# A change to a kernel

A Trainium2 kernel in Tile. Each change is traced through the code before it is run; then its result is given, and at the end why.

## The inputs

From the reference program:

~~~python
D_MODEL = 1024
BATCH = 1
SEQ = 256
DEPTH = 2
BRANCH_WIDTH = 512
N_BRANCHES = 3
SWA_Q_HEADS = 8
SWA_KV_HEADS = 2
SWA_GROUP = SWA_Q_HEADS // SWA_KV_HEADS
SWA_HEAD_DIM = BRANCH_WIDTH // SWA_Q_HEADS
WINDOW = 128
N_BUCKETS = 32
MAX_DISTANCE = 128
CONV_CHANNELS = BRANCH_WIDTH
CONV_WIDTH = 31
MLA_HEADS = 8
MLA_Q_RANK = 256
MLA_KV_RANK = 128
MLA_NOPE_DIM = 64
MLA_ROPE_DIM = 32
MLA_V_DIM = BRANCH_WIDTH // MLA_HEADS
ROPE_THETA = 10000.0
Q_BLOCK = 128
D_FF = 4 * D_MODEL
EPS = 1e-6
NEG_INF = -1e30
IN_SPLIT_SIZES = (
    SWA_Q_HEADS * SWA_HEAD_DIM,
    SWA_KV_HEADS * SWA_HEAD_DIM,
    SWA_KV_HEADS * SWA_HEAD_DIM,
    2 * CONV_CHANNELS,
    MLA_Q_RANK,
    MLA_KV_RANK,
    MLA_ROPE_DIM,
    N_BRANCHES * D_MODEL,
)
IN_COLS = sum(IN_SPLIT_SIZES)
IN_SPLIT_POINTS = tuple(sum(IN_SPLIT_SIZES[: i + 1]) for i in range(len(IN_SPLIT_SIZES) - 1))
GRID_W = 64
CTX_LEN = 256
RET_HEADS = 4
RET_DK = 128
RET_DV = 128
RET_CHUNK = 128
NA_HEADS = 8
def setup_inputs(seed=0):
    out = dict(first_inputs(seed))
    for name, value in second_inputs(seed + 1).items():
        if name != "x":
            out[name + "_2"] = value
    return out
def setup_inputs(seed=0):
    import zlib
    import numpy as np
    out = dict(_drawn_inputs(seed))
    spreads = {}
    factors = {'swa_sinks': 7.705,
     'g_q_norm': 8.0,
     'g_kv_norm': 4.817,
     'b_dw': 2.871,
     'b_conv_ln': 5.753,
     'ctx_2': 3.421,
     'b_mod_2': 5.042,
     'ab_log_decay_2': 28.64,
     'ab_rpb_2': 64.0,
     'pool_scale_2': 5.812,
     'moe_b_r1_2': 40.706,
     'moe_b_r2_2': 46.406}
    for name, (base, spread) in spreads.items():
        noise = np.random.default_rng([zlib.crc32(name.encode()), seed]).standard_normal(out[name].shape)
        drawn = base * np.exp(spread * noise) if base else spread * noise
        out[name] = jnp.asarray(drawn.astype(out[name].dtype))
    for name, factor in factors.items():
        out[name] = (out[name] * factor).astype(out[name].dtype)
    return out
~~~

## The kernel

This version passes the check below. Parts that the changes do not touch are left out, as marked.

~~~python
import math
from contextlib import ExitStack
import numpy as np
import concourse.bass as bass
import concourse.tile as tile
from concourse import mybir
F32 = mybir.dt.float32
F32R = mybir.dt.float32r
BF16 = mybir.dt.bfloat16
U32 = mybir.dt.uint32
I32 = mybir.dt.int32
AF = mybir.ActivationFunctionType
# ... lines 13 to 43 left out
def consts_k():
    return [("ident", np.eye(128)), ("ones", np.ones((128, 128)))]
# ... lines 46 to 52 left out
def pack(items):
    off, parts, o = {}, [], 0
    for n, a in items:
# ... lines 56 to 58 left out
        parts.append(a.astype(np.float32) if a.dtype != np.float32 else a)
# ... lines 60 to 97 left out
def consts_m():
# ... lines 99 to 103 left out
    ws = np.clip(q - 8, 0, 48)[:, None]
    ok = (k[None, :] >= ws) & (k[None, :] < ws + 16)
# ... lines 106 to 113 left out
def pool_bands():
    s = np.arange(256)[:, None]
    bands = []
    for w in (2, 4, 8, 16):
        lo, hi, r = pool_counts(w)
        m = np.where((s >= lo) & (s < hi), r, 0.0) - (s == np.arange(256))
        bands.append(np.stack([m[:128, :136], m[128:, 120:]]))
# ... lines 121 to 141 left out
                                                     np.asarray(i["moe_b_r2_2"])[l].reshape(-1)])) for l in range(2)], 1)),
    ]
PB_W = [("modsel", 8), ("cvec", 16), ("bmod", 96), ("lng", 32), ("lnb", 32), ("ldec", 8), ("psc", 8), ("br", 80)]
def host_b(i):
    out = {}
    out["wmod"] = np.ascontiguousarray(i["w_mod_2"])
    out["pB"] = pack(params_b(i))[1]
    out["cB"] = pack(consts_b())[1]
    out["cM"] = pack(consts_m())[1]
    out["ctxT"] = np.ascontiguousarray(np.asarray(i["ctx_2"])[0].T.reshape(8, 128, 256).transpose(1, 0, 2))
    out["wab"] = chunks(np.asarray(i["ab_w_in_2"])[0])
    out["wabo"] = chunks(np.asarray(i["ab_w_out_2"])[0])
    rpb = np.asarray(i["ab_rpb_2"])[0]
    w1 = np.asarray(i["moe_w_r1_2"])
    w2 = np.asarray(i["moe_w_r2_2"]).transpose(0, 2, 1, 3).reshape(2, D, 32)
    w = np.concatenate([w1, np.zeros_like(w1), w2], -1)
    out["wr"] = np.ascontiguousarray(w.reshape(2, 8, 128, 40).transpose(2, 0, 1, 3)).reshape(128, -1)
    out["lnout"] = np.stack([np.asarray(i["ln_g_2"])[1, 1], np.asarray(i["ln_b_2"])[1, 1]])
    out["cC"] = pack(consts_c())[1]
    out["cP"] = pack(pool_bands())[1]
    pw = np.asarray(i["pool_w_2"])[0]
    out["poolw"] = np.ascontiguousarray(pw.reshape(4, 2, 128, 256).transpose(2, 0, 1, 3)).reshape(128, 2048)
    out["wg"] = np.ascontiguousarray(i["moe_w_gate_2"])
    out["wu"] = np.ascontiguousarray(i["moe_w_up_2"])
    out["wdn2"] = np.ascontiguousarray(i["moe_w_down_2"])
    rpb = np.pad(rpb, ((0, 0), (0, 0), (48, 48)))
    rpb = np.stack([rpb[:, 7 - r:11 - r] for r in range(4)])
    out["rpb"] = np.ascontiguousarray(np.broadcast_to(rpb[:, :, :, None, :], (4, 8, 4, 64, 127)))
    return out
def params_a(i):
    return [
        ("gmix", cols128(i["g_mix"])),
        ("gmlp", cols128(i["g_mlp"])),
        ("gfin", cols128(i["g_final"])),
        ("sink", bcast(i["swa_sinks"])),
        ("gq", cols128(i["g_q_norm"])),
        ("gkv", cols128(i["g_kv_norm"])),
        ("taps", np.moveaxis(np.asarray(i["w_dw"]).reshape(2, 31, 4, 128), (3, 0, 2, 1), (0, 1, 2, 3))),
        ("bdw", cols128(i["b_dw"])),
        ("gcl", cols128(i["g_conv_ln"])),
        ("bcl", cols128(i["b_conv_ln"])),
    ]
PA_W = [("gmix", 16), ("gmlp", 16), ("gfin", 8), ("sink", 16), ("gq", 4), ("gkv", 2), ("taps", 248),
        ("bdw", 8), ("gcl", 8), ("bcl", 8)]
def host_a(i):
    w_in = np.asarray(i["w_in"])
    qs, ks, vs, us = w_in[:, :, :512], w_in[:, :, 512:640], w_in[:, :, 640:768], w_in[:, :, 768:1792]
    cq, ckv, kpe, gts = w_in[:, :, 1792:2048], w_in[:, :, 2048:2176], w_in[:, :, 2176:2208], w_in[:, :, 2208:]
    L = 2
    qp = qs.reshape(L, D, 2, 4, 64).transpose(0, 1, 3, 2, 4).reshape(L, D, 512)
    kpes = np.concatenate([kpe[..., 16:], kpe[..., :16]], -1)
    g1 = np.concatenate([ks, vs, ckv, kpe, kpe, kpes, kpes], -1)
    full = np.concatenate([us, g1, qp, gts], -1)
    out = {}
    out["win"] = np.stack([chunks(full[l]) for l in range(L)])
    out["wcq"] = np.ascontiguousarray(cq.reshape(L, 8, 128, 256).transpose(0, 2, 1, 3)).reshape(L, 128, 2048)
    wq = np.asarray(i["w_q_up"]).reshape(L, 2, 128, 8, 96)
    pe = wq[..., 64:]
    wq = np.concatenate([wq[..., :64], pe, pe[..., 16:], pe[..., :16]], -1)
    out["wqu"] = np.ascontiguousarray(wq.transpose(0, 2, 1, 3, 4)).reshape(L, 128, 2048)
    wkv = np.asarray(i["w_kv_up"]).reshape(L, 128, 8, 128)
    out["wkv"] = np.ascontiguousarray(np.concatenate(
        [wkv[..., :64].reshape(L, 128, 512), wkv[..., 64:].reshape(L, 128, 512)], -1))
    wb = np.asarray(i["w_branch"])
    wb0 = wb[:, 0].reshape(L, 2, 4, 64, D).transpose(0, 2, 1, 3, 4).reshape(L, 1, 512, D)
    wb = np.concatenate([wb0, wb[:, 1:]], 1)
    out["wbr"] = np.stack([np.concatenate([chunks(wb[l, n])[:, 0] for n in range(3)], 0) for l in range(L)])
    out["wout"] = np.stack([chunks(np.asarray(i["w_out"])[l]) for l in range(L)])
    wup = np.asarray(i["w_up"]).reshape(L, D, 8, 128, 4).transpose(0, 1, 2, 4, 3).reshape(L, D, 4096)
    out["wup"] = np.stack([chunks(wup[l]) for l in range(L)])
    out["wdn"] = np.ascontiguousarray(i["w_down"])
    out["xT"] = np.ascontiguousarray(np.asarray(i["x"])[0].T.reshape(8, 128, 256).transpose(1, 0, 2))
    out["pos"] = np.ascontiguousarray(np.asarray(i["positions"]).reshape(1, 256))
    out["pA"] = pack(params_a(i))[1]
    out["cA"] = pack(consts_a())[1]
    rel = np.asarray(i["rel_bias"])
    bcol = (np.arange(128) % 32)[:, None]
    gsel = np.arange(128)[:, None] // 32 == np.arange(4)[None, :]
    out["relc"] = pack([("rel", np.concatenate([rel] * 4, 0)), ("bcol", bcol), ("gsel", gsel)])[1]
    out["relc"] = np.ascontiguousarray(np.pad(out["relc"], ((0, 0), (0, 1))))
    out["cK"] = pack(consts_k())[1]
    out["cS"] = pack(swa_mask())[1]
    return out
NMW = 16
NAW = 8
class K:
    def __init__(self, tc, ctx, t, dbg=None):
        self.tc, self.nc, self.t, self.ctx = tc, tc.nc, t, ctx
        self.dbg = dbg or {}
    def dump(self, name, ap):
        if name in self.dbg:
            self.nc.sync.dma_start(self.dbg[name], ap)
    def pool(self, st, name, bufs=1, **kw):
        return st.enter_context(self.tc.tile_pool(name=name, bufs=bufs, reuse_waits="tile", **kw))
    def const(self, pool, items, name, key, eng=None):
        off, a = pack(items)
        c = pool.tile([128, a.shape[1]], F32, name=name)
        (eng or self.nc.scalar).dma_start(c, self.t[key])
        return lambda n: c[:, off[n][0]:off[n][0] + off[n][1]]
    def split(self, raw):
        nc = self.nc
        hi = self.whp.tile([128, 2048], F32R, name="wh")
        nc.scalar.copy(hi, raw)
        lo = self.wlp.tile([128, 2048], F32R, name="wl")
        nc.vector.tensor_sub(lo, raw, hi.bitcast(F32))
        return hi, lo
    def load_w(self, src, split=True):
        raw = self.wp.tile([128, 2048], F32, name="w")
        self.nc.sync.dma_start(raw, src)
        return self.split(raw) if split else raw
    def mm3(self, ps, wh, wl, xh, xl, start, stop):
        nc = self.nc
        nc.tensor.matmul(ps, wh, xh, start=start, stop=False, skip_group_check=True)
        nc.tensor.matmul(ps, wh, xl, start=False, stop=False, skip_group_check=True)
        nc.tensor.matmul(ps, wl, xh, start=False, stop=stop, skip_group_check=True)
    def mmt(self):
        return self.pmm.tile([128, 2, 256], F32, name="mm")
    def smt(self):
        return self.psm.tile([128, 512], F32, name="sm")
    @staticmethod
    def through(gen):
        while True:
            try:
                next(gen)
            except StopIteration as e:
                return e.value
    def proj(self, *a, **kw):
        return self.through(self.gproj(*a, **kw))
    def rows_proj(self, *a, **kw):
        return self.through(self.grows(*a, **kw))
    def gproj(self, srcs, x, blocks=4, width=512, kh=4, banks=None, k0=0, last=True):
        banks = banks or [self.mmt() for _ in range(blocks // 2)]
        for s, src in enumerate(srcs):
            wh, wl = self.load_w(src)
            wh = wh.rearrange("p (k c) -> p k c", c=width)
            wl = wl.rearrange("p (k c) -> p k c", c=width)
            for b in range(blocks):
                for k in range(kh):
                    kk = s * kh + k
                    cs = slice(b * 128, b * 128 + 128)
                    self.mm3(banks[b // 2][:, b % 2, :], wh[:, k, cs], wl[:, k, cs], x(0, kk), x(1, kk),
                             start=(k0 + kk == 0 and b % 2 == 0), stop=(last and kk == len(srcs) * kh - 1))
            yield
        return banks
    def grows(self, srcs, x):
        nc = self.nc
        banks = [self.mmt().rearrange("p a b -> p (a b)") for _ in range(2)]
        for s, src in enumerate(srcs):
            wh, wl = self.load_w(src)
            wh = wh.rearrange("p (k c) -> p k c", c=512)
            wl = wl.rearrange("p (k c) -> p k c", c=512)
            for b in range(2):
                tk = slice(b * 128, b * 128 + 128)
                for k in range(4):
                    kk = s * 4 + k
                    for n, (a, w) in enumerate(((0, wh), (0, wl), (1, wh))):
                        nc.tensor.matmul(banks[b], x(a, kk)[:, tk], w[:, k, :], start=(kk == 0 and n == 0),
                                         stop=(kk == 7 and n == 2), skip_group_check=True)
            yield
        return banks
    @staticmethod
    def b2(r, n=2):
        return r[:, None, :].to_broadcast([128, n, 256])
    def split_to(self, src, scale=None, hi=None, lo=None):
        nc = self.nc
        if scale is None:
# ... lines 308 to 312 left out
    def rsqrt(self, y, v, w, iters=3):
        nc = self.nc
        a = self.sp.tile([128, w], F32, name=f"rsq{w}")
        nc.vector.tensor_single_scalar(a.bitcast(I32), v.bitcast(I32), 1, op=ALU.logical_shift_right)
        nc.vector.tensor_scalar(y.bitcast(I32), a.bitcast(I32), -1, 0x5F3759DF, op0=ALU.mult, op1=ALU.add)
        for _ in range(iters):
# ... lines 319 to 322 left out
    def s256(self, name, bufs=1):
        return self.sp.tile([128, 256], F32, name=name, bufs=bufs)
    def setup(self):
# ... lines 326 to 334 left out
        self.ident, self.ones = ck("ident"), ck("ones")
    def open_ab(self):
# ... lines 337 to 341 left out
        self.sp = self.pool(st, "sp", 1)
# ... lines 343 to 357 left out
    def rope_tables(self):
# ... lines 359 to 362 left out
        pi = self.ring("ropep", (128, 256), I32)
        nc.scalar.dma_start(pi, self.t["pos"].broadcast_to([128, 256]))
        ws = self.ring("ropew", (128, 3, 256))
        pf, a, k = ws[:, 0, :], ws[:, 1, :], ws[:, 2, :]
# ... lines 367 to 384 left out
    def t5_bias(self):
# ... lines 386 to 388 left out
        pq = tp.tile([128, 2], I32, name="pq")
        nc.gpsimd.dma_start(pq, t["pos"].rearrange("o (b q) -> q (o b)", b=2), allow_slow_non_contiguous=True)
        pk = tp.tile([128, 256], I32, name="pk")
# ... lines 392 to 414 left out
        for i in range(3):
# ... lines 416 to 422 left out
            parts.append(bd.rearrange("p g h -> p (g h)"))
# ... lines 424 to 459 left out
        ps = self.smt()
# ... lines 461 to 471 left out
    def layer_a(self, l):
# ... lines 473 to 484 left out
        for banks, dst in zip(bu, (ua, ug)):
            for b, ps in enumerate(banks):
# ... lines 487 to 495 left out
        ps = self.smt()
        vr = self.sp.tile([128, 2, 128], F32, name="vr")
        for b in range(2):
            nc.tensor.transpose(ps[:, b * 128:(b + 1) * 128], vT[:, b * 128:(b + 1) * 128], self.ident)
# ... lines 500 to 508 left out
        ps = self.proj([t["wcq"][l]], xg, blocks=2, width=256, kh=8)[0]
# ... lines 510 to 512 left out
        for b, ps in enumerate(banks):
# ... lines 514 to 519 left out
        def gate(i):
            banks = self.proj([win[l, 4 + i, h] for h in range(2)], xg)
            g = self.a4("gate", *(("z", 2) if i < 2 else ("gate", 3)))
            for b, ps in enumerate(banks):
# ... lines 524 to 539 left out
        def branch(n):
            y = ys[n]
            for c in range(2):
                banks = self.proj([t["wbr"][l, 2 * n + c]], lambda part, k: y[part][:, k, :])
                g = gates[2 * n + c]
                for b, ps in enumerate(banks):
# ... lines 546 to 557 left out
        for _ in mods:
# ... lines 559 to 563 left out
        for c in range(2):
            banks = self.proj([t["wout"][l, c, h] for h in range(2)], lambda part, k: (zh, zl)[part][:, k, :])
            for b, ps in enumerate(banks):
# ... lines 567 to 583 left out
    def attend(self, qk, nkeys, scale, bias, sink, pv):
        nc = self.nc
        per = 512 // nkeys
        sm8 = lambda n: self.sp.tile([128, 8], F32, name=n, bufs=2)
        mx, nm, den, rd, es = sm8("mx"), sm8("nm"), sm8("den"), sm8("rd"), sm8("es")
        for g in range(2):
# ... lines 590 to 614 left out
            for kt in range(nkeys // 128):
                ps = self.smt()
                for i in range(4):
                    nc.tensor.transpose(ps[:, i * 128:(i + 1) * 128], pt[:, i, kt * 128:(kt + 1) * 128], self.ident)
                sb = self.ptp.tile([128, 4, 128], F32, name="PT")
                nc.scalar.copy(sb.rearrange("p a b -> p (a b)"), ps)
                sbs.append(sb)
# ... lines 622 to 624 left out
    def swa(self, l, qT, kT, vr):
# ... lines 626 to 628 left out
        for blk in range(2):
# ... lines 630 to 635 left out
            def pv(g, sbs):
                for kt, sb in enumerate(sbs):
# ... lines 638 to 654 left out
        ps = self.smt()
# ... lines 656 to 692 left out
    def mla(self, l):
# ... lines 694 to 696 left out
        for blk in range(2):
# ... lines 698 to 702 left out
            def pv(g, sbs):
                for i in range(4):
                    h = 4 * g + i
                    for kt, sb in enumerate(sbs):
# ... lines 707 to 730 left out
        ps = self.smt()
# ... lines 732 to 738 left out
        ps = self.smt()
# ... lines 740 to 754 left out
    def mlp(self, l):
        nc, t = self.nc, self.t
        xg = self.rms_in("gmlp", l)
        acc = [self.smt() for _ in range(3)] + [self.pmd.tile([128, 512], F32, name="md")]
        def up(g):
            banks = self.proj([t["wup"][l, g, h] for h in range(2)], xg)
            hh, hl = self.ytile("hh"), self.ytile("hl")
            for b, ps in enumerate(banks):
# ... lines 763 to 780 left out
        ps = self.mmt()
# ... lines 782 to 799 left out
    def mod_setup(self):
        nc = self.nc
        cv = self.PB("cvec")
        sg = self.sp.tile([128, 16], F32, name="csg")
# ... lines 804 to 810 left out
    def mods(self, i):
        nc = self.nc
        w = self.t["wmod"][i].rearrange("(p k) c -> p k c", k=8)
        for g in range(3):
            ps = self.pmod.tile([128, 512], F32, name="mod")
            for k in range(8):
                wt = self.load_w(w[:, k, g * 2048:(g + 1) * 2048], split=False)
                for n in range(4):
                    nc.tensor.matmul(ps[n * 32:(n + 1) * 32, :], self.sc32[:, k, :], wt[:, n * 512:(n + 1) * 512],
# ... lines 820 to 845 left out
    def decay_tables(self):
        nc = self.nc
        lg = self.lg = self.pb.tile([128, 8], F32, name="lg")
        s8 = lambda n: self.sp.tile([128, 8], F32, name=n)
# ... lines 850 to 892 left out
    def ctx_part(self):
# ... lines 894 to 901 left out
        for b, ps in enumerate(self.rows_proj(src(0), x)):
            nc.vector.tensor_copy(kc[:, b, :], ps)
        for b, ps in enumerate(self.rows_proj(src(1), x)):
            nc.vector.tensor_copy(vc[:, b, :], ps)
        wd = self.sp.tile([128, 2, 2, 4], F32, name="cdec")
# ... lines 907 to 924 left out
        for b, ps in enumerate(self.proj(src(2), x)):
            nc.vector.tensor_copy(self.nkc[:, 2 * b:2 * b + 2, :], ps)
        self.nvc = self.pbn.tile([128, 2, 512], F32, name="nvc")
        for b, ps in enumerate(self.rows_proj(src(3), x)):
            nc.vector.tensor_copy(self.nvc[:, b, :], ps)
    def rope_x(self, banks, dst, tab):
        nc = self.nc
        c, s = self.CB(tab + "c"), self.CB(tab + "s")
        for b, ps in enumerate(banks):
# ... lines 934 to 939 left out
    def mixer(self):
# ... lines 941 to 949 left out
        for b, ps in enumerate(self.proj(src(6), x)):
            nc.vector.tensor_copy(nqT[:, 2 * b:2 * b + 2, :], ps)
        nkT = self.n4("nkT")
        for b, ps in enumerate(self.proj(src(2), x)):
            nc.vector.tensor_copy(nkT[:, 2 * b:2 * b + 2, :], ps)
        nv = self.n4("nv", (128, 2, 512))
        for b, ps in enumerate(self.rows_proj(src(3), x)):
# ... lines 957 to 960 left out
        def g_ret():
            rq, rk = self.n4("rq"), self.n4("rk")
            rv, rg = self.n4("rv", (128, 2, 512)), self.n4("rg", (128, 2, 512))
            self.rope_x((yield from self.gproj(src(4), x)), rq, "q")
            self.rope_x((yield from self.gproj(src(0), x)), rk, "k")
            for b, ps in enumerate((yield from self.grows(src(1), x))):
                nc.vector.tensor_copy(rv[:, b, :], ps)
            for b, ps in enumerate((yield from self.grows(src(5), x))):
# ... lines 969 to 971 left out
            args.extend((rq, rk, rv, rg))
# ... lines 973 to 989 left out
    def affines(self):
# ... lines 991 to 993 left out
        for i, j, m, o in ((0, 0, 0, 24), (0, 1, 1, 0), (1, 0, 1, 24)):
# ... lines 995 to 1001 left out
            t = (self.cp if j else self.sp).tile([128, 2, 8], F32, name=f"mod{i}{j}")
# ... lines 1003 to 1006 left out
    def route_prep(self, l):
        nc = self.nc
        ab, W = self.mod1[l, 0], self.wr[:, l]
        ps = self.smt()
# ... lines 1011 to 1015 left out
        ps = self.smt()
# ... lines 1017 to 1019 left out
        ps = self.smt()
        nc.tensor.transpose(ps[0:16, 0:128], ab.rearrange("p a k -> p (a k)"), self.ident)
# ... lines 1022 to 1027 left out
    def rows(self, halves=(0, 1)):
# ... lines 1029 to 1031 left out
        st = self.sp.tile([128, 2, 2, 6], F32, name="bnst")
        mv = self.sp.tile([128, 2, 2], F32, name="bnmv")
        for n, c in enumerate(halves):
            for b in range(2):
# ... lines 1036 to 1039 left out
                for k in range(4):
                    nc.tensor.transpose(ps[:, k * 128:(k + 1) * 128], self.xT[:, c * 4 + k, b * 128:(b + 1) * 128], self.ident)
# ... lines 1042 to 1045 left out
        v, r, nm = (self.sp.tile([128, 2], F32, name=x) for x in ("rowv", "rowr", "rown"))
# ... lines 1047 to 1050 left out
    def spread(self, ps, cols):
        for b in range(2):
            self.nc.tensor.matmul(ps[:, b * 128:(b + 1) * 128], cols[:, b:b + 1].to_broadcast([128, 128]), self.ident,
                                  start=True, stop=True)
        return self.b2(ps)
    def state(self, i, j, mu, r, ps, order=(0, 1, 2, 3)):
# ... lines 1057 to 1064 left out
    def final(self, out):
        nc = self.nc
        V = nc.vector
        banks, mu, r, _ = self.rows()
# ... lines 1069 to 1075 left out
    def na(self, nqT, nkT, nv):
# ... lines 1077 to 1079 left out
        s8 = lambda n: self.sp.tile([128, 8], F32, name=n, bufs=2)
        stat = [[s8(n) for n in ("den", "mx", "nm", "rd")] for _ in range(2)]
# ... lines 1082 to 1099 left out
        def back(u):
# ... lines 1101 to 1106 left out
            for kt in range(4):
                nc.tensor.transpose(pt[:, kt * 128:(kt + 1) * 128], P[:, kt * 128:(kt + 1) * 128], self.ident)
# ... lines 1109 to 1125 left out
    def retention(self, rq, rk, rv, rg):
# ... lines 1127 to 1141 left out
        def back(h):
            att, qd = parts.pop(h)
            for b in range(2):
                tk = slice(b * 128, (b + 1) * 128)
                out = ops[b][:, h * 128:(h + 1) * 128]
                for j in range(2):
                    nc.tensor.matmul(out, att[:, j, tk], rv[:, j, h * 128:(h + 1) * 128], start=(j == 0), stop=False,
# ... lines 1149 to 1158 left out
        mu, va, r = (self.sp.tile([128, 8], F32, name=n) for n in ("gmu", "gva", "gr"))
# ... lines 1160 to 1173 left out
        for b in range(2):
            ps = self.smt().rearrange("p (a b) -> p a b", a=4)
            for h in range(4):
                nc.tensor.transpose(ps[:, h, :], o[:, b, h * 128:(h + 1) * 128], self.ident)
# ... lines 1178 to 1180 left out
    def pool_prep(self):
# ... lines 1182 to 1191 left out
        self.pls2 = self.sp.tile([128, 8], F32, name="pls2")
        nc.vector.tensor_mul(self.pls2, self.PB("psc"), self.mc[1][:, 16:24])
    def pool_mixer(self):
# ... lines 1195 to 1204 left out
        def window(g):
# ... lines 1206 to 1211 left out
            zs[g] = self.hdp.tile([128, 2, 256], F32, name="plz", tag="hT" if g % 2 else "hd")
# ... lines 1213 to 1231 left out
    def moe(self, l, halves=(0, 1)):
# ... lines 1233 to 1236 left out
        sm = lambda name, n, dt=F32: self.sp.tile([128, 2, n], dt, name=name)
# ... lines 1238 to 1240 left out
        for n, c in enumerate(halves):
# ... lines 1242 to 1244 left out
        lT = self.sp.tile([40, 256], F32, name="lT")
# ... lines 1246 to 1248 left out
        for b in range(2):
            nc.tensor.transpose(psl[:, b * 40:b * 40 + 40], lT[:, b * 128:(b + 1) * 128], self.ident[0:40, 0:40])
# ... lines 1251 to 1254 left out
        for b in range(2):
            V.scalar_tensor_tensor(lgt[:, b], psl[:, b * 40:b * 40 + 40], r[:, b:b + 1], nr[:, b], op0=ALU.mult, op1=ALU.add)
        tr = self.trp.tile([128, 2, 1024], F32, name="tr")
        for c in halves:
            for b in range(2):
                nc.scalar.activation(tr[:, b].rearrange("p (k a) -> p k a", k=8)[:, :, c * 64:(c + 1) * 64],
                                     banks[b][c].rearrange("p (a k) -> p k a", k=8), AF.Identity, bias=nm[:, b:b + 1],
                                     scale=r[:, b:b + 1])
        def top(x, n, name):
            m8, i8, ix = sm(name + "m", 8), sm(name + "i", 8, U32), sm(name + "x", n)
            for b in range(2):
                V.max(m8[:, b], x[:, b])
                V.max_index(i8[:, b], m8[:, b], x[:, b])
            V.tensor_copy(ix, i8[:, :, 0:n])
            return m8, ix
        gm, gi = top(lgt[:, :, 0:8], 1, "g")
        off, le = sm("off", 4), sm("le", 32)
        for b in range(2):
            V.tensor_scalar(off[:, b], iota[:, 0:4], gi[:, b], -1.0e38, op0=ALU.not_equal, op1=ALU.mult)
        for b in range(2):
            V.tensor_tensor(le[:, b].rearrange("p (g e) -> p g e", g=4), lgt[:, b, 8:40].rearrange("p (g e) -> p g e", g=4),
                            off[:, b, :, None].to_broadcast([128, 4, 8]), op=ALU.add)
        em, ei = top(le, 2, "e")
        A, o2 = sm("selA", 32, BF16), sm("o2", 32)
        for b in range(2):
            V.tensor_scalar(o2[:, b], iota[:, 0:32], ei[:, b, 1:2], None, op0=ALU.is_equal)
        for b in range(2):
            V.scalar_tensor_tensor(A[:, b], iota[:, 0:32], ei[:, b, 0:1], o2[:, b], op0=ALU.is_equal, op1=ALU.add)
        ps = self.smt()
        nc.tensor.matmul(ps[:, 0:64], self.trib, A.rearrange("p b e -> p (b e)"), start=True, stop=False, skip_group_check=True)
        nc.tensor.matmul(ps[:, 32:64], self.oneb, A[:, 0], start=False, stop=True, skip_group_check=True)
        pos = sm("pos", 32)
        V.tensor_scalar(pos, A, -1.0, 1000.0, op0=ALU.add, op1=ALU.mult)
        V.tensor_add(pos, pos, ps[:, 0:64].rearrange("p (b e) -> p b e", b=2))
        dms = [None] * 16
        def dispatch(p):
            d = self.dmp.tile([128, 2, 2, 64], F32, name="Dm")
            V.tensor_tensor(d, CC("iota")[:, None, None, 0:64].to_broadcast([128, 2, 2, 64]),
                            pos[:, :, 2 * p:2 * p + 2, None].to_broadcast([128, 2, 2, 64]), op=ALU.is_equal)
            dms[p] = d.rearrange("p b e s -> p b (e s)")
        xsel, sct, wsl = [None] * 16, [None] * 16, [None] * 16
        def gather(p):
            dispatch(p)
            xsel[p] = self.xsp.tile([128, 8, 128], F32, name="xs")
        def gather_half(p, h):
            ps = self.pmod.tile([128, 4, 128], F32, name="mod") if h else self.mmt().rearrange("p a b -> p (a b)").rearrange(
                "p (k s) -> p k s", k=4)
            for k in range(4):
                kk = h * 4 + k
                for b in range(2):
                    nc.tensor.matmul(ps[:, k, :], tr[:, b, kk * 128:(kk + 1) * 128], dms[p][:, b], start=(b == 0),
                                     stop=(b == 1))
            ab = self.mod2[l]
            for k in range(4):
                kk = h * 4 + k
                if k % 2:
                    nc.scalar.activation(xsel[p][:, kk, :], ps[:, k, :], AF.Identity, bias=ab[:, 1, kk:kk + 1],
                                         scale=ab[:, 0, kk:kk + 1])
                else:
                    V.tensor_scalar(xsel[p][:, kk, :], ps[:, k, :], ab[:, 0, kk:kk + 1], ab[:, 1, kk:kk + 1], op0=ALU.mult,
                                    op1=ALU.add)
        def scatter(p):
            d = dms[p]
            ps = self.pmod.tile([128, 2, 256], F32, name="mod")
            for b in range(2):
                nc.tensor.transpose(ps[:, 0, b * 128:(b + 1) * 128], d[:, b], self.ident)
            for b in range(2):
                nc.tensor.matmul(ps[:, 1, 0:2], d[:, b], comb[:, b, 2 * p:2 * p + 2], start=(b == 0), stop=(b == 1),
                                 skip_group_check=True)
            s = self.scp.tile([128, 256], F32R, name="sct")
            w = self.scp.tile([128, 1], F32, name="wsl")
            V.tensor_copy(s, ps[:, 0, :])
            V.tensor_copy(w[0:64], ps[0:64, 1, 0:1])
            V.tensor_copy(w[64:128], ps[64:128, 1, 1:2])
            sct[p], wsl[p] = s, w
        wts = self.wts
        def gateup(p):
            x = xsel[p]
            outs = []
            for j in range(2):
                ps = flat(self.mmt())
                for k in range(8):
                    for e in range(2):
                        nc.tensor.matmul(ps[e * 64:(e + 1) * 64, :], x[:, k, e * 64:(e + 1) * 64],
                                         wts[l, p][j][e][k // 4][:, (k % 4) * 512:(k % 4 + 1) * 512], start=(k == 0),
                                         stop=(k == 7), skip_group_check=True)
                outs.append(ps)
            g, u = outs
            th = self.hdp.tile([128, 512], F32, name="th")
            hd = self.hdp.tile([128, 512], F32, name="hd")
            nc.scalar.activation(th, g, AF.Tanh, scale=0.5)
            V.scalar_tensor_tensor(th, th, 1.0, g, op0=ALU.add, op1=ALU.mult)
            V.scalar_tensor_tensor(hd.rearrange("p (k a) -> p a k", k=4), th.rearrange("p (a k) -> p a k", k=4), 0.5,
                                   u.rearrange("p (a k) -> p a k", k=4), op0=ALU.mult, op1=ALU.mult)
            return hd
        gather(0)
        gather_half(0, 0)
        gather_half(0, 1)
        hd = gateup(0)
        ge, gs, w1, w2 = sm("ge", 4), sm("gs", 1), sm("w1", 1), sm("w2", 1)
        V.tensor_sub(ge, lgt[:, :, 0:4], bc(gm[:, :, 0:1], 4))
        nc.scalar.activation(ge, ge, AF.Exp)
        V.tensor_reduce(gs, ge, axis=AX.X, op=ALU.add)
        V.reciprocal(gs, gs)
        V.tensor_sub(w2, em[:, :, 1:2], em[:, :, 0:1])
        nc.scalar.activation(w2, w2, AF.Exp)
        V.tensor_scalar(w1, w2, 1.0, None, op0=ALU.add)
        V.reciprocal(w1, w1)
        V.tensor_mul(w1, w1, gs)
        V.tensor_mul(w2, w2, w1)
        comb = sm("comb", 32)
        for b in range(2):
            V.tensor_scalar(comb[:, b], iota[:, 0:32], ei[:, b, 0:1], w1[:, b], op0=ALU.is_equal, op1=ALU.mult)
        V.tensor_mul(o2, o2, bc(w2, 32))
        V.tensor_add(comb, comb, o2)
        scatter(0)
        self.state(l, 0, mu, r, self.pmod.tile([128, 2, 256], F32, name="mod"))
        ps = self.smt()
        nc.tensor.matmul(ps[:, 0:32], self.oneb, A[:, 0], start=True, stop=False)
        nc.tensor.matmul(ps[:, 0:32], self.oneb, A[:, 1], start=False, stop=True)
        ov = sm("ov", 32)
        V.scalar_tensor_tensor(ov, pos, 63.5, comb, op0=ALU.is_ge, op1=ALU.mult)
        cnt = self.sp.tile([128, 1], F32, name="cnt")
# ... lines 1378 to 1384 stand in the diff
        def down(p, hd):
            ps = flat(self.mmt())
            for k in range(4):
                nc.tensor.transpose(ps[:, k * 128:(k + 1) * 128], hd[:, k * 128:(k + 1) * 128], self.ident)
            hT = self.hdp.tile([128, 4, 128], F32, name="hT")
            nc.scalar.copy(hT.rearrange("p a b -> p (a b)"), ps)
            if p < 15:
                gather_half(p + 1, 1)
            for half in range(2):
                ps = flat(self.mmt())
                for k in range(4):
                    for e in range(2):
                        o = k * 512 if p == 15 else (k % 2) * 1024 + half * 512
                        w = wts[l, p][2][e][half if p == 15 else k // 2]
                        nc.tensor.matmul(ps[e * 64:(e + 1) * 64, :], hT[:, k, e * 64:(e + 1) * 64], w[:, o:o + 512],
                                         start=(k == 0), stop=(k == 3), skip_group_check=True)
                yh = self.yp.tile([128, 512], F32R, name="yh")
                yl = self.yp.tile([128, 512], F32R, name="yl")
                self.split_to(ps, wsl[p], hi=yh, lo=yl)
                for d in range(4):
                    dd = half * 4 + d
                    cs = slice(d * 128, (d + 1) * 128)
                    o = acc[dd // 2][:, dd % 2, :]
                    nc.tensor.matmul(o, yh[:, cs], sct[p], start=(p == 0 and dd % 2 == 0), stop=False, skip_group_check=True)
                    nc.tensor.matmul(o, yl[:, cs], sct[p], start=False, stop=(p == 15), skip_group_check=True)
        for p in range(16):
            if p < 15:
                self.loads(l, p + 1)
            elif l == 0:
                self.loads(1, 0)
            if p:
                hd = gateup(p)
                scatter(p)
            if p < 15:
                gather(p + 1)
                gather_half(p + 1, 0)
            down(p, hd)
            if p == 2 and l == 0:
                self.pool_prep()
            if p == 5:
                rv = nc.values_load(cnti[0:1, 0:1], min_val=0, max_val=256)
                with tc.If(rv > 64):
                    self.overflow(l, ov, cnts, tr)
            if p == 14 and l == 1:
                self.gb = self.trp.tile([128, 2, 1024], F32, name="gb", tag="tr")
                nc.scalar.dma_start(self.gb, t["lnout"][None].broadcast_to([128, 2, 1024]))
        for k in range(8):
            V.scalar_tensor_tensor(self.xT[:, k, :], acc[k // 2][:, k % 2, :], m[:, 40 + k:41 + k], self.xT[:, k, :],
                                   op0=ALU.mult, op1=ALU.add)
    def loads(self, l, p):
        t = self.t
        ws = []
# ... lines 1437 to 1449 stand in the diff
        st = self.smw = ExitStack()
        self.mwp = self.pool(st, "mwp", 1, side="right")
        self.wts, self.nmw = {}, 0
    def open_c(self):
        st = self.sc = ExitStack()
        pc = self.pc = self.pool(st, "pc")
        self.CC = self.const(pc, consts_c(), "cc", "cC", self.nc.gpsimd)
        self.trib, self.oneb = (pc.tile([128, 128], BF16, name=n) for n in ("trib", "oneb"))
        self.nc.vector.tensor_copy(self.trib, self.CC("tri"))
        self.nc.vector.tensor_copy(self.oneb, self.ones)
        self.xsp = self.pool(st, "xsp", 2)
        self.trp = self.pool(st, "trp", 1)
        self.dmp = self.pool(st, "dmp", 3)
        self.scp = self.pool(st, "scp", 3)
        self.hdp = self.pool(st, "hdp", 1)
        self.yp = self.pool(st, "yp", 2)
        self.sp = self.pool(st, "sp3", 1)
        if NMW > 12:
            self.mwq = self.pool(self.smw, "mwq", 1, side="right")
    def overflow(self, l, ov, cnts, tr):
        nc, t, tc = self.nc, self.t, self.tc
        V = nc.vector
        m = self.mc[l]
        flat = lambda ps: ps.rearrange("p a b -> p (a b)")
        ps = flat(self.mmt())
        for b in range(2):
            nc.tensor.transpose(ps[0:32, b * 128:(b + 1) * 128], ov[:, b, :], self.ident)
        ovT = self.yp.tile([32, 256], F32, name="ovT", tag="yh")
        V.tensor_copy(ovT, ps[0:32, 0:256])
        nc.sync.dma_start(t["scr_ov"], ovT)
        nc.sync.dma_start(t["scr_cnt"], cnts[0:1])
        ab = self.mod2[l]
        tT = self.xsp.tile([128, 8, 256], F32, name="tT", tag="tT", bufs=1)
        for k in range(8):
            ps = self.mmt()
            for b in range(2):
                nc.tensor.transpose(ps[:, 0, b * 128:(b + 1) * 128], tr[:, b, k * 128:(k + 1) * 128], self.ident)
            V.tensor_scalar(tT[:, k, :], ps[:, 0, :], ab[:, 0, k:k + 1], ab[:, 1, k:k + 1], op0=ALU.mult, op1=ALU.add)
        with tc.For_i(0, 32, 1) as i:
            c = self.yp.tile([1, 1], I32, name="ovc", tag="yh")
            nc.sync.dma_start(c, t["scr_cnt"][:, bass.ds(i, 1)])
            rv = nc.values_load(c, min_val=0, max_val=256)
            with tc.If(rv > 64):
                row = self.yp.tile([128, 256], F32, name="ovr", tag="yh")
                nc.sync.dma_start(row, t["scr_ov"][bass.ds(i, 1), :].broadcast_to([128, 256]))
                hid = [self.yp.tile([128, 2, 256], F32, name="ohd", tag="yl") for _ in range(2)]
                for c in range(4):
                    pg = self.mmt()
                    for j, src in enumerate((t["wg"], t["wu"])):
                        v = src[l, bass.ds(i, 1), :, c * 128:(c + 1) * 128].rearrange("o (p k) c -> p (o k) c", k=8)
                        for kh in range(2):
                            w = self.hdp.tile([128, 4, 128], F32, name="ow", tag="hT")
                            nc.sync.dma_start(w, v[:, kh * 4:kh * 4 + 4, :])
                            for k in range(4):
                                nc.tensor.matmul(pg[:, j, :], w[:, k, :], tT[:, kh * 4 + k, :], start=(j + kh + k == 0),
                                                 stop=(kh == 1 and k == 3), skip_group_check=True)
                    h = hid[c // 2][:, c % 2, :]
                    th = self.hdp.tile([128, 256], F32, name="oth", tag="th")
                    nc.scalar.activation(th, pg[:, 0, :], AF.Tanh, scale=0.5)
                    V.scalar_tensor_tensor(th, th, 1.0, pg[:, 0, :], op0=ALU.add, op1=ALU.mult)
                    V.scalar_tensor_tensor(th, th, 0.5, pg[:, 1, :], op0=ALU.mult, op1=ALU.mult)
                    V.tensor_mul(h, th, row)
                for d in range(4):
                    ps = self.mmt()
                    for c in range(4):
                        wd = self.hdp.tile([128, 256], F32, name="owd", tag="hT")
                        nc.sync.dma_start(wd, t["wdn2"][l, bass.ds(i, 1), c * 128:(c + 1) * 128, d * 256:(d + 1) * 256].rearrange(
                            "o p c -> (o p) c"))
                        for k in range(2):
                            nc.tensor.matmul(ps[:, k, :], wd[:, k * 128:(k + 1) * 128], hid[c // 2][:, c % 2, :],
                                             start=(c == 0 and k == 0), stop=(c == 3), skip_group_check=True)
                    for k in range(2):
                        dd = d * 2 + k
                        V.scalar_tensor_tensor(self.xT[:, dd, :], ps[:, k, :], m[:, 40 + dd:41 + dd], self.xT[:, dd, :],
                                               op0=ALU.mult, op1=ALU.add)
    def params(self):
        nc, t = self.nc, self.t
        self.cp = self.pool(self.ctx, "const")
        po, pw = offsets(PA_W)
        pa = self.cp.tile([128, pw], F32, name="ppa")
        nc.scalar.dma_start(pa, t["pA"])
        bo, bw = offsets(PB_W)
        pb = self.cp.tile([128, bw], F32, name="ppb")
        nc.gpsimd.dma_start(pb, t["pB"])
        self.P = lambda n: pa[:, po[n][0]:po[n][0] + po[n][1]]
        self.PB = lambda n: pb[:, bo[n][0]:bo[n][0] + bo[n][1]]
        self.mc = [self.cp.tile([128, 48], F32, name="mc0"), self.cp.tile([128, 48], F32, name="mc1")]
        self.mctx = self.cp.tile([128, 16], F32, name="mctx")
        self.wr = self.cp.tile([128, 2, 8, 40], F32, name="wr")
        nc.gpsimd.dma_start(self.wr.rearrange("p l k c -> p (l k c)"), t["wr"])
    def run(self, out):
        nc = self.nc
        self.params()
        self.setup()
        self.open_ab()
        for l in range(2):
            self.layer_a(l)
        self.sa.close()
        self.open_b()
        self.decay_tables()
        self.affines()
        r = self.rms_stat(self.s256("mr"), self.mp)
        for k in range(8):
            nc.vector.scalar_tensor_tensor(self.xT[:, k, :], self.xT[:, k, :], self.P("gfin")[:, k:k + 1], r,
                                           op0=ALU.mult, op1=ALU.mult)
        self.dump("xf", self.xT)
        self.ctx_part()
        self.mixer()
        self.sbx.close()
        self.open_mw()
        self.loads(0, 0)
        self.sab.close()
        self.open_c()
        self.moe(0)
        self.pool_mixer()
        self.moe(1, (1, 0))
        self.final(out)
        self.sc.close()
        self.smw.close()
_SCRATCH = [("scr_bk", (49152,), BF16), ("scr_bias", (8, 49152), F32), ("scr_ov", (32, 256), F32), ("scr_mod", (2, 16, 128), F32),
            ("scr_cnt", (1, 32), I32)]
def build(tc, t, out):
    with ExitStack() as ctx:
        k = K(tc, ctx, t)
        k.run(out)
def kernel(**inputs):
    import concourse.bacc as bacc
    from concourse.bass_utils import run_bass_kernel_spmd
    arrays = host_a(inputs)
    arrays.update(host_b(inputs))
    nc = bacc.Bacc("TRN2", target_bir_lowering=False, num_devices=1)
    t = {n: nc.dram_tensor(n, a.shape, mybir.dt.from_np(a.dtype), kind="ExternalInput").ap() for n, a in arrays.items()}
    for n, shape, dt in _SCRATCH:
        t[n] = nc.dram_tensor(n, shape, dt, kind="Internal").ap()
    out = nc.dram_tensor("out", (256, 1024), F32, kind="ExternalOutput").ap()
    with tile.TileContext(nc) as tc:
        build(tc, t, out)
    r = run_bass_kernel_spmd(nc, [arrays], core_ids=[0]).results[0]["out"]
    return np.asarray(r).reshape(1, 256, 1024)
~~~

## The check

Each version is built for the chip and then run in the instruction-level simulator with its race detector on. The run must end, and the outputs must be finite and agree with the reference within bounds. A version can fail by a data race, a semaphore race, a deadlock, NaN or inf, wrong values, a read of memory that it has not written, or a refusal by the build. The simulator fills memory that was never written with NaN and refuses most reads of bytes that still belong to an earlier tile. Tile gives a tile its slot at its first write; tiles of one tag take their slots in the order in which the code first writes them, while other ready work may be reordered; a deadlock over slots is found when the kernel is built.

## Change 1, to the kernel above

~~~diff
--- before.py
+++ after.py
@@ -1378,7 +1378,7 @@
         V.tensor_reduce(cnt, ps[:, 0:32], axis=AX.X, op=ALU.max)
         cnti = self.sp.tile([128, 1], I32, name="cnti")
         V.tensor_copy(cnti, cnt)
-        cnts = self.sp.tile([128, 32], I32, name="cnts")
+        cnts = self.cnts = self.sp.tile([128, 32], I32, name="cnts")
         V.tensor_copy(cnts, ps[:, 0:32])
         acc = [self.smt() for _ in range(3)] + [self.pmd.tile([128, 512], F32, name="md")]
         acc = [a.rearrange("p (a b) -> p a b", a=2) for a in acc]
@@ -1437,13 +1437,16 @@
         for n, k in (("wg", 8), ("wu", 8), ("wdn2", 4)):
             w = [[None, None], [None, None]]
             cols = k == 4 and p == 15
+            if n == "wg" and p > 1:
+                rv = [self.nc.values_load(self.cnts[0:1, 2 * p + e:2 * p + e + 1], engines=[mybir.EngineType.SP], min_val=0,
+                                          max_val=256) for e in range(2)]
             for e, h in ((0, 0), (1, 0), (0, 1), (1, 1)) if cols else ((0, 0), (0, 1), (1, 0), (1, 1)):
                 v = t[n][l, 2 * p + e].rearrange("(p k) c -> p k c", k=k)
                 i = self.nmw % NMW
                 self.nmw += 1
                 wt = w[e][h] = (self.mwp if i < 12 else self.mwq).tile([128, 2048], F32, name="mw", tag=f"mw{i}")
                 v = v[:, :, h * 512:(h + 1) * 512] if cols else v[:, h * k // 2:(h + 1) * k // 2, :]
-                self.nc.sync.dma_start(wt.rearrange("p (k c) -> p k c", k=4 if cols else k // 2), v)
+                self.nc.sync.dma_start(wt.rearrange("p (k c) -> p k c", k=4 if cols else k // 2), v, **(dict(cond=rv[e] > 0) if p > 1 else {}))
             ws.append(w)
         self.wts[l, p] = ws
     def open_mw(self):
~~~

### Trace

1. Hunks, in order.
- Hunk 1, in `moe`: the SBUF tile `cnts` (pool `sp3`, [128, 32] int32) is also stored as `self.cnts`. No instruction changes.
- Hunk 2a, in `loads`: for `n == "wg"` and `p > 1`, two `values_load` on SP read `self.cnts[0:1, 2p+e]` into `rv[0]`, `rv[1]`.
- Hunk 2b: for `p > 1` all twelve weight DMAs into the tiles tagged `mw{i}` (pools `mwp`, `mwq`) take `cond=rv[e] > 0`.

2. Is `self.cnts` set and written before its first read? Calls to `loads`: `loads(0, 0)` in `run`, `loads(l, p + 1)` for p = 0..14, `loads(1, 0)` at l = 0, p = 15. Arguments 0 and 1 fail `p > 1` and load unconditionally. The first read is `loads(0, 2)` on trip p = 1, after `V.tensor_copy(cnts, ps[:, 0:32])`, which stands before the loop. In `moe(1)` the name is rebound and written before `loads(1, 2)`. Closed by that copy.

3. Indices and scope. p = 2 reads columns 4, 5; p = 8 reads 16, 17; p = 15 reads 30, 31, inside 32. `rv` is made on the `wg` pass and reused for `wu` and `wdn2` in the same call. The counts are `oneb` times `A[:, 0]` plus `oneb` times `A[:, 1]`: tokens per expert. A token adds at most 1 per expert when its two choices differ, so 0..256 fits `max_val=256`. Column 2p+e matches `t[n][l, 2 * p + e]`.

4. Operand legality and SP neighbours. An int32 SBUF element is four-byte aligned; the register is loaded on SP, the engine that issues `self.nc.sync.dma_start`. SP now stalls at `loads(l, 2)` until `cnts` is written. `cnts` depends on `A` and on Vector work issued before the loop, none of which needs a later SP DMA, so no cycle forms. In `moe(1)` the new `cnts` reuses the one slot of its tag; its release waits for the last reader of the old tile, the load in `loads(0, 15)`, which comes earlier in the code. How the builder treats the semaphore of a skipped DMA is not in the printed lines, and the Trainium skill does not say; the finding below does not rest on it.

5. Who reads a tile whose DMA is skipped? `gateup(p)` runs `for k in range(8): for e in range(2)` with `wts[l, p][j][e][k // 4]` as moving operand, and `down` reads `wts[l, p][2][e][...]`. Neither has a condition. The DMA is the only writer of `wt`. With `cnts[2p+e] == 0` all six tiles of that expert are read without a write.

6. What do those slots hold? `i = self.nmw % 16`, twelve tiles per call, `bufs=1` per tag. `loads(0,0)`: nmw 0..11, tags mw0..11. `loads(0,1)`: nmw 12..23, tags mw12..15, mw0..7. Both are unconditional, so all sixteen slots are filled once. `loads(0,2)`: nmw 24..35, tags mw8..15, mw0..3. `loads(0,8)`: nmw 96..107, tags mw0..11. `loads(1,15)`: nmw 372..383, tags mw4..15. A skipped tile therefore holds finite weights of an earlier tile, not NaN.

7. Would the arithmetic hide it? For an empty expert `A` is 0, `pos` is (0 − 1)·1000 plus a zero prefix, so `is_equal` against iota 0..63 gives zeros in `d`. Then `wsl` and `sct` are zero for those 64 rows, and finite garbage times zero adds nothing to `acc`. The values would agree. The access is still a matmul read of bytes last written under an earlier tile's name, which the simulator refuses.

8. Does an empty expert occur among 4..31? 256 tokens give 512 picks over 32 experts, mean 16; uniform routing would leave none empty. The inputs scale `moe_b_r1_2` by 40.706 and `moe_b_r2_2` by 46.406, and these biases are the same for every token. The base spread is left out. Factors of that size push tokens towards one group and a few experts in it, and top-2 of eight inside a favoured group starves the rest. There are 56 conditional experts over two layers, so at least one zero count is very likely.

9. Remaining places. `overflow` reads `cnts` and loads its own weights, unchanged. No tile is added; the only growth is two SP registers per call, 56 loads in all.

10. Weighing. Names, indices and ordering close. A build refusal over `cond` or registers, or a hang on a skipped increment, cannot be shown from the printed lines. The fault that follows on every schedule, once a count is zero, is the first matmul in `gateup(p)` reading an `mw` slot still owned by an earlier tile. The forecast is a refused read at the first empty expert with p > 1; a pass needs every such expert to be non-empty.

Verdict before the run: it reads memory that it has not written, or goes out of bounds (chance of passing: 20 in 100).

### Result

The version read memory that it had not written, or went out of bounds.

~~~text
RuntimeError: Attempt to read data for sbuf tensor mw_12197 (id: 1105) accessed memory that's potentially conflicting with
  - mw_11857 (line 1447, 
~~~

## Trying a fix

Steps 5 to 7 found it: `mw_12197` is read after its conditional DMA was skipped, while its bytes belong to `mw_11857`, created at line 1447, the `wt` line; the message is cut there. Each conditional tile needs an unconditional whole-tile write first.

~~~diff
--- before.py
+++ after.py
@@ -1447,4 +1447,6 @@
                 wt = w[e][h] = (self.mwp if i < 12 else self.mwq).tile([128, 2048], F32, name="mw", tag=f"mw{i}")
                 v = v[:, :, h * 512:(h + 1) * 512] if cols else v[:, h * k // 2:(h + 1) * k // 2, :]
+                if p > 1:
+                    self.nc.gpsimd.memset(wt, 0.0)
                 self.nc.sync.dma_start(wt.rearrange("p (k c) -> p k c", k=4 if cols else k // 2), v, **(dict(cond=rv[e] > 0) if p > 1 else {}))
             ws.append(w)
~~~

The memset takes the slot and writes all 2048 columns; the DMA is ordered after it, so a skipped expert reads zeros that add nothing. It adds 336 memsets and no space. Pool now waits on slot releases, some from `gateup` calls later in the code, as the DMAs already did. Remaining risks are schedule changes, and a race or later fault around skipped DMAs that the refusal hid; a pass is likelier than not. Chance of passing: 77 in 100.

The patched version passed the check.

The run confirms that the refused read is gone; the patched version was not run on a chip. The patch cures the fault: an empty expert's tiles now hold zeros of their own, and the conditional DMAs stay. Each conditional load now waits for its memset too, even for an expert with tokens.

## Why change 1 failed

The rule is the check's own: the simulator refuses most reads, this matmul read among them, made through a new tile of bytes that still belong to an earlier tile, even where a later factor is zero. In the original kernel every weight DMA ran, so each new tile was written before its readers. By the code only the checker objects to the stale read: the stale weights are finite, and `wsl` and `sct` are zero for an empty expert. The memsets therefore mend whose bytes are read and, by the code, no output value. A chip run: not run.

The trace in hindsight. Steps 5 and 6 and the last sentence of step 7 decided the case and hold: the readers are unconditional, and the bytes belong to an earlier tile and are refused rather than read as NaN. The printed part of the message names the two tiles but not the reading instruction or the skipped DMA, which the trace takes from the code. Step 8 rested on a guess, since the base spread of the router biases is left out; the refused read bears out that a conditional expert was empty. Step 4 left the handling of a skipped DMA open, and step 10 left a refusal over `cond` or registers open. The build accepted both, and the patched version ends in the simulator, so no reader hung behind a skipped DMA there. The patched version does not test the argument of step 7 that stale weights times zero add nothing, because it puts zeros in those tiles.

To carry over. When a DMA that is a tile's only writer gains `cond=`, check whether the readers are skipped too and whether the tile is created anew on each trip. A read of a freshly created tile whose write is skipped meets an earlier tile's bytes, most reads of which the simulator refuses, even where the result is multiplied by zero, or memory that was never written, which it fills with NaN.
